# A change to a kernel

A Trainium2 kernel in raw Bass. Each change is traced through the code before it is run; then its result is given, and at the end why.

## The inputs

From the reference program:

~~~python
D_MODEL = 1024
BATCH = 1
SEQ = 1024
DEPTH = 2
DEC_BATCH = 8
DEC_SEQ = 8
PAST_LEN = 512
PAGE_SIZE = 128
N_EVEN = (DEPTH + 1) // 2
N_ODD = DEPTH // 2
N_HEADS = 8
HEAD_DIM = 64
N_KV_HEADS = 2
KV_GROUP = N_HEADS // N_KV_HEADS
D_ATTN = N_HEADS * HEAD_DIM
D_KV = N_KV_HEADS * HEAD_DIM
N_IDX_HEADS = 8
D_IDX = 64
TOPK_MAX = 256
Q_BLOCK = 128
ROPE_THETA = 10000.0
POOL_WINDOWS = (2, 4, 8, 16)
N_POOL_GROUPS = 4
D_POOL = D_MODEL // 2
D_POOL_GROUP = D_POOL // N_POOL_GROUPS
POOL_BUF = 15
D_IN_EVEN = D_ATTN + 2 * D_KV + N_IDX_HEADS * D_IDX + D_IDX + N_IDX_HEADS + D_POOL
D_OUT_EVEN = D_ATTN + D_POOL
D_SGU = D_MODEL
N_SGU_HEADS = 8
D_SGU_HEAD = D_SGU // N_SGU_HEADS
CHUNK = 128
D_FF = -(-8 * D_MODEL // (3 * 256)) * 256
EPS = 1e-6
kernel_name = 'hybrid_dsa_pool_gmlp_decode_step'
_drawn_inputs = setup_inputs
def setup_inputs(seed: int = 0) -> dict:
    key = jax.random.key(seed)
    ks = jax.random.split(key, 32)
    f32 = jnp.float32
    n_pages = PAST_LEN // PAGE_SIZE
    n_pool = (DEC_BATCH * n_pages * 5) // 4
    def nrm(k, shape, scale=1.0):
        return scale * jax.random.normal(k, shape, f32)
    def gain(k, shape):
        return 1.0 + 0.05 * jax.random.normal(k, shape, f32)
    page_table = jax.random.permutation(ks[6], n_pool)[:DEC_BATCH * n_pages].reshape(DEC_BATCH, n_pages).astype(jnp.int32)
    return {
        'x_prompt': nrm(ks[0], (BATCH, SEQ, D_MODEL)),
        'x_sample': nrm(ks[1], (DEC_BATCH, DEC_SEQ, D_MODEL)),
        'cache_k': nrm(ks[2], (N_EVEN, n_pool, PAGE_SIZE, N_KV_HEADS, HEAD_DIM)),
        'cache_v': nrm(ks[3], (N_EVEN, n_pool, PAGE_SIZE, N_KV_HEADS, HEAD_DIM)),
        'cache_idx_k': nrm(ks[4], (N_EVEN, n_pool, PAGE_SIZE, D_IDX)),
        'state_pool': nrm(ks[5], (N_EVEN, DEC_BATCH, POOL_BUF, D_POOL)),
        'page_table': page_table,
        'norm_mix_pre': gain(ks[7], (DEPTH, D_MODEL)),
        'norm_mix_post': gain(ks[8], (DEPTH, D_MODEL)),
        'norm_ffn_pre': gain(ks[9], (DEPTH, D_MODEL)),
        'norm_ffn_post': gain(ks[10], (DEPTH, D_MODEL)),
        'w_in_even': nrm(ks[11], (N_EVEN, D_MODEL, D_IN_EVEN), D_MODEL ** -0.5),
        'w_out_even': nrm(ks[12], (N_EVEN, D_OUT_EVEN, D_MODEL), D_OUT_EVEN ** -0.5),
        'w_pool_group': nrm(ks[13], (N_EVEN, N_POOL_GROUPS, D_POOL_GROUP, D_POOL_GROUP), D_POOL_GROUP ** -0.5),
        'pool_scale': gain(ks[14], (N_EVEN, D_POOL)),
        'w_in_odd': nrm(ks[15], (N_ODD, D_MODEL, 2 * D_SGU), D_MODEL ** -0.5),
        'sgu_norm_g': gain(ks[16], (N_ODD, D_SGU)),
        'sgu_norm_b': nrm(ks[17], (N_ODD, D_SGU), 0.02),
        'w_spatial': nrm(ks[18], (N_ODD, N_SGU_HEADS, CHUNK, CHUNK), CHUNK ** -0.5),
        'b_spatial': gain(ks[19], (N_ODD, N_SGU_HEADS, CHUNK)),
        'w_out_odd': nrm(ks[20], (N_ODD, D_SGU, D_MODEL), D_SGU ** -0.5),
        'w_ffn_gate_up': nrm(ks[21], (DEPTH, D_MODEL, 2 * D_FF), D_MODEL ** -0.5),
        'w_ffn_down': nrm(ks[22], (DEPTH, D_FF, D_MODEL), D_FF ** -0.5),
    }
def setup_inputs(seed=0):
    import zlib
    import numpy as np
    out = dict(_drawn_inputs(seed))
    spreads = {}
    factors = {'sgu_norm_b': 2.881}
    for name, (base, spread) in spreads.items():
        noise = np.random.default_rng([zlib.crc32(name.encode()), seed]).standard_normal(out[name].shape)
        drawn = base * np.exp(spread * noise) if base else spread * noise
        out[name] = __import__('jax').numpy.asarray(drawn.astype(out[name].dtype))
    for name, factor in factors.items():
        out[name] = (out[name] * factor).astype(out[name].dtype)
    return out
~~~

## The kernel

This version passes the check below. Parts that the changes do not touch are left out, as marked.

~~~python
from contextlib import ExitStack
import numpy as np
import concourse.bass as bass
from concourse import mybir
F32 = mybir.dt.float32
F32R = mybir.dt.float32r
BF16 = mybir.dt.bfloat16
I32 = mybir.dt.int32
ALU = mybir.AluOpType
ACT = mybir.ActivationFunctionType
AX = mybir.AxisListType
ds = bass.ds
P = 128
D = 1024
NB = D // P
# ... lines 16 to 20 left out
NPG = PAST // PAGE
HEADS, HD = 8, 64
# ... lines 23 to 28 left out
T = (512, 512 + NS)
# ... lines 30 to 36 left out
PGRP = 8
# ... lines 38 to 62 left out
    same = (r[:, None] // DT == r[None, :] // DT) & (r[None, :] <= r[:, None])
# ... lines 64 to 67 left out
    row, col = r[:, None, None], r[None, None, :]
# ... lines 69 to 104 left out
    for ph in out:
        ph.c0, ph.win = chunk, list(win)
        ph.base = {k: v for k, v in freed.items()}
        ph.prev = [(prev.free[p], freed[prev.free[p], p]) if prev else None for p in (0, 1)]
        ph.hb = FH * gus + 1
        gus += ph.name == "gu"
        ph.off = chunk % 2
# ... lines 112 to 116 left out
        ph.end = {k: v for k, v in freed.items()}
# ... lines 118 to 122 left out
def wait(eng, sem, value):
    if isinstance(value, int):
        if value > 0:
            eng.wait_ge(sem, value)
        return
    eng.wait_ge(sem, value)
    eng.nop(nofuse=True)
def build_kernel(nc, ins, outs):
# ... lines 131 to 134 left out
    with ExitStack() as ctx:
        start = (nc.sbuf_base + 63) // 64 * 64
        cursor = [start]
        def place(name, shape, dt, at=None):
            size = 2 if dt == BF16 else 4
            n = size * int(np.prod(shape[1:]))
            if at is None:
                at = cursor[0]
# ... lines 143 to 145 left out
        X, x_at = place("resid", [P, NB, T[1]], F32)
# ... lines 147 to 149 left out
        WR, _ = place("w_raw", [P, 2, FH * P], F32)
        WH, _ = place("w_hi", [P, 2, FH * P], F32R)
        WL, _ = place("w_lo", [P, 2, FH * P], F32R)
        KT, kt_at = place("keys_t", [P, SEQ + NS], F32)
        IKT, _ = place("idx_keys_t", [P, SEQ + NS], F32)
        VN, _ = place("values", [P, 9, P], F32)
        IW, _ = place("idx_weights", [P, 9, 8], F32)
        SB, sb_at = place("scores1", [P, 3328 + KCOL + 8], F32)
        SA, sa_at = place("scores0", [P, 896], F32)
        SQ, sq_at = place("squares", [P, 2, T[1]], F32)
        TT, tt_at = place("temps", [P, 2, T[1]], F32)
        SS, _ = place("square_sums", [P, 5 * P], F32)
        RT, _ = place("root_rstd", [P, 2, 5], F32)
        CT, ct_at = place("constants", [P, NKEEP], F32)
        GC, _ = place("gains", [P, 84], F32)
        IDB, _ = place("ident_bf16", [P, P], BF16)
        MCB, _ = place("causal_bf16", [P, P], BF16)
        IWT, _ = place("idx_weights_t", [8, NS], F32)
        M8, _ = place("top8", [P, 5, 8], F32)
        NSUM, _ = place("square_totals", [P, 4], F32)
        MX, _ = place("row_stats", [P, 4, 16], F32)
        PGT, _ = place("pages", [1, DB * NPG], I32)
        T16, _ = place("first_windows", [P, 16], F32)
        ZERO, _ = place("zero_columns", [P, 16], F32)
        RB1, eb_at = place("root_of_input1", [P, T[1]], F32)
        EB, _ = place("spread_bf16", [NS, DB, NS], BF16, eb_at)
# ... lines 176 to 192 left out
        IKN = over("idx_keys_rows", [P, 5, HD], F32, h_at, 6944)
        XN = over("x_rows", [P, 5, D], F32, h_at, 7552)
        GN = over("gain_rows", [84, P], F32, h_at, 0)
# ... lines 196 to 248 left out
        PS = ctx.enter_context(nc.psum_tensor("psum", [P, 8, 512], F32))
        PSF = PS[:].rearrange("p b n -> p (b n)")
# ... lines 251 to 255 left out
        def const(name, rows=P):
            a, b = CN[name]
            return CT[0:rows, a:b]
        IDENT, ONES, TRIL = const("ident"), const("ones"), const("tril")
        sems = {}
        def S(name):
            if name not in sems:
                sems[name] = ctx.enter_context(nc.semaphore(name))
            return sems[name]
# ... lines 265 to 282 left out
        ROW_BANK = (6, 4)
        LAST_BANK = (4, 0, 2, 6, 4)
# ... lines 285 to 336 left out
        GAIN_POST = ((G_MIX_POST, 0), (G_FFN_POST, 0), (G_MIX_POST, 1), (G_FFN_POST, 1))
        GAIN_PRE = ((G_FFN_PRE, 0), (G_MIX_PRE, 1), (G_FFN_PRE, 1))
        OUT_AT = ((0, 1), (2,), (3,), (4,), (5,), (6,), (7,), (), ())
        GU_AT = ((1, 2, 3, 5, 6, 7, 9, 10), (1, 2, 3, 4, 5, 6, 7, 8))
# ... lines 341 to 377 left out
        def logits(x, t, rows=P):
# ... lines 379 to 388 left out
        def _(sp):
# ... lines 390 to 458 left out
            def in_stage(g):
                ph = phase("in", g)
                rows = slice(512 * g, 512 * g + 512)
# ... lines 462 to 698 left out
        def _(pe):
            def chunk(ph, i, p, x_hi, x_lo, ready=None, passed=None, order=None):
# ... lines 701 to 711 left out
                for k in order:
                    if ready:
                        ready(k)
                    at = slice(P * k, P * k + P)
# ... lines 716 to 735 left out
            def first_pair(ph, split, m=None, pre=None, root_at=None):
                g = ph.g
                for p in (0, 1):
# ... lines 739 to 742 left out
                    wait(pe, S(f"free_{e}{p}"), ph.base[e, p])
                def products(k, p, parts):
                    at = slice(P * k, P * k + P)
# ... lines 746 to 751 left out
                def squares(k):
# ... lines 753 to 756 left out
                    if k < NB - 1:
                        j = (3, 5, 6).index(k)
                        pe.wait_ge(S("sq_two"), PAIRS * m + j + 1)
                        add_sums(even_square(2 * j, g), g).then_inc(S("sq_used"), 1)
# ... lines 761 to 764 left out
                    close_sums().then_inc(S("n_sum"), 1)
# ... lines 766 to 820 left out
            def hidden_post(g, s):
# ... lines 822 to 826 left out
                mm.then_inc(S("n_sum"), 1)
# ... lines 828 to 830 left out
            def hidden_pre(g, s):
# ... lines 832 to 835 left out
                mm.then_inc(S("n_sum"), 1)
# ... lines 837 to 847 left out
            def open_sums():
                pe.matmul(PS[:, 7, 0:10], ONES, ZERO[:, 0:10], start=True, stop=False)
            def add_sums(src, g):
                for k, lo, w in tiles(g):
                    mm = pe.matmul(PS[0:w, 7, 2 * k:2 * k + 1], src[:, lo:lo + w], ONES[:, 0:1], start=False, stop=False)
                return mm
            def close_sums():
                return pe.matmul(PS[:, 7, 0:10], ONES, ZERO[:, 0:10], start=False, stop=True)
            def hold(n):
                for _ in range(n):
                    pe.matmul(PS[:, 0, 0:256], IDENT, CT[:, 0:256], start=True, stop=True)
            def block_sums(mp, g, idle=0):
                open_sums()
                pe.wait_ge(S("ss_p"), 7 * (mp + 1))
                add_sums(SS, g)
                hold(idle)
                pe.wait_ge(S("sq_p"), 8 * mp + NB)
                add_sums(SQ[:, 1, :], g)
                close_sums().then_inc(S("n_sum"), 1)
            def spread(r, g):
                pe.wait_ge(S("n_rc"), r + 1)
                for k, lo, w in tiles(g):
                    mm = pe.matmul(PSF[:, 4 * 512 + lo:4 * 512 + lo + w], RT[0:w, 1, k:k + 1].to_broadcast([w, P]),
# ... lines 871 to 884 stand in the diff
                n = X_BLOCKS[i]
                if i == 0:
                    pe.wait_ge(S("x_in"), 144)
                if i >= 2:
                    pe.wait_ge(S("xt_cp"), 8 + i - 1)
                for k in range(4):
                    mm = pe.transpose(PS[:, 1 + 2 * (i % 2), P * k:P * k + P], XN[:, k, P * n:P * n + P], IDENT)
                mm.then_inc(S("xt_ps"), 1)
            def next_sample():
                for n in range(NB):
                    mm = pe.transpose(PS[:, 5, NS * n:NS * n + NS], XN[0:NS, 4, P * n:P * n + P], IDENT[0:NS, 0:NS])
                mm.then_inc(S("xt_ps"), 1)
            def next_sums():
                pe.wait_ge(S("ss_p"), 14)
                pe.wait_ge(S("ss_s"), 2)
# ... lines 900 to 908 stand in the diff
                c0, off = 512 * g, ph.off
                own, other = 4 + 2 * off, 6 - 2 * off
                def pooled(pg):
                    pe.wait_ge(S("pool_d"), 4 * g + pg + 1)
                    if pg == 0:
                        pe.wait_ge(S("wp_in"), 16)
                        pe.wait_ge(S("iw_rows"), g + 1)
                    elif pg == 1:
                        pe.wait_ge(S("nat_a"), 3 * g + 1)
# ... lines 918 to 921 left out
                    for b, lo, hi in halves(g):
                        mm = pe.matmul(PS[:, (own if pg % 2 else other) + b, 0:hi - lo], WPG[:, pg, :], PD[:, pg % 2, lo:hi], start=True, stop=True)
                    mm.then_inc(S("pool_mm"), 1)
                def opening():
                    LATE = 3
                    def block(local, k):
                        p = ph.slot(local)
                        if k == 0:
# ... lines 930 to 932 left out
                            wait(pe, S(f"free_a{p}"), ph.base["a", p])
                        for w, x in ((WH, a_hi), (WH, a_lo), (WL, a_hi)):
                            for b, lo, hi in halves(g):
                                mm = pe.matmul(PS[:, 2 * p + b, 0:hi - lo], w[:, p, P * k:P * k + P], x(k)[:, lo:hi],
# ... lines 937 to 946 left out
                for local in range(2, 15):
                    chunk(ph, local // 2, ph.slot(local), a_hi, a_lo)
                    if local == 2:
                        pe.wait_ge(S("rope_out"), 10 * g + 1)
                        rows_of(KT[:, c0:c0 + T[g]], P, own, g, IDENT)
# ... lines 952 to 961 stand in the diff
                    if local == 6:
                        pooled(2)
                    if local == 8:
                        pooled(3)
                    if g == 0:
# ... lines 967 to 972 left out
                if g:
                    pe.wait_ge(S("free_a0"), ph.end["a", 0])
                    for pg in range(4):
                        pe.transpose(PS[0:BUF, 0, P * pg:P * pg + P], XPE[:, pg, 512:512 + BUF], IDENT)
                    pe.wait_ge(S("xs_cp"), 1)
                    for pg in range(4):
                        mm = pe.transpose(PS[0:NS, 1, P * pg:P * pg + P], GXS[:, pg, :], IDENT)
                    mm.then_inc(S("xp_ps"), 1)
                pe.wait_ge(S(f"free_a{off}"), ph.end["a", off])
                rows_of(SQ[:, off, 0:T[g]], P, 2 * off, g, IDENT)
# ... lines 983 to 1025 left out
            def index_sample(q):
# ... lines 1027 to 1032 left out
                if step == 1:
                    if b:
                        mix(b - 1)
                    else:
                        pe.wait_ge(S("nat_a"), 6)
# ... lines 1038 to 1092 left out
            def attend_sample():
                pe.wait_ge(S("pt_lo"), kbase(8, 0))
                pe.wait_ge(S("exp"), 64)
                def turn(b):
                    q, at = divmod(NPG * b, PGRP)
# ... lines 1098 to 1109 left out
                def values(b):
                    q, at = divmod(NPG * b, PGRP)
# ... lines 1112 to 1222 left out
            def resid_rows():
                for k in range(5):
# ... lines 1225 to 1228 left out
                    turned_rows(X, k, ROW_BANK[k % 2], 0, NB).then_inc(S("y_ps"), 1)
            def last_rows():
# ... lines 1231 to 1233 left out
                pe.wait_ge(S("ss_p"), 7 * (mp + 1))
# ... lines 1235 to 1237 left out
                pe.wait_ge(S("sq_p"), 8 * mp + NB)
                add_sums(SQ[:, 1, :], 1)
                close_sums().then_inc(S("n_sum"), 1)
# ... lines 1241 to 1250 left out
            def first_resid(k):
# ... lines 1252 to 1256 left out
                for n in range(NB):
                    mm = pe.transpose(PS[:, 4 + n // 4, P * (n % 4):P * (n % 4) + P], XG[:, n, P * k:P * k + P], IDENT)
                mm.then_inc(S("y_ps"), 1)
            def first_mixed(k):
                if k == 0:
                    pe.wait_ge(S("x_t"), 8 * post_at(0, 3) + NB)
                    pe.wait_ge(S("n_rt"), r_at("post", 0, 3) + 1)
                else:
                    pe.wait_ge(S("y_cp"), 2 * k)
                for n in range(NB):
                    mm = pe.transpose(PS[:, 6 + n // 4, P * (n % 4):P * (n % 4) + P], YG[:, n, P * k:P * k + P], IDENT)
# ... lines 1268 to 1275 stand in the diff
                pe.transpose(PS[:, 7, P * pg:P * pg + DB * BUF], SPN[:, P * pg:P * pg + P],
                             IDENT[0:DB * BUF, 0:DB * BUF]).then_inc(S("setup_pe"), 1)
            in_stage(0)
            index(0)
            pe.wait_ge(S("idx_r"), 16)
            spread(1, 1)
            pe.wait_ge(S("nat_a"), 3)
# ... lines 1283 to 1325 left out
            rows = {(0, 6): lambda: hidden_post(0, 3)}
# ... lines 1327 to 1339 left out
        def _(act):
            def hi_part(ph, i, p):
                wait(act, S(f"w_in{p}"), ph.win[p] + 16 * ph.nd * (i + 1))
                n = ph.kt * P
                act.activation(WH[:, p, 0:n], WR[:, p, 0:n], ACT.Copy).then_inc(S("w_hi"), 1)
# ... lines 1345 to 1369 left out
            def warm(func):
                wait(act, S("warm"), warmed[0])
                warmed[0] += 1
                act.activation(MX[0:1, 3, 0:1], const("ident")[0:1, 0:1], func).then_inc(S("warm"), 1)
            def root(r, g):
                act.wait_ge(S("n_sum"), r + 1)
                for lo, hi, w in ((0, 4, P), (4, 5, NS)):
                    if lo < NT[g]:
                        ins_ = act.activation(RT[0:w, 0, lo:hi], PS[0:w, 7, 2 * lo:2 * hi].rearrange("p (k a) -> p k a", a=2)[:, :, 0],
                                              ACT.Sqrt, scale=1.0 / D, bias=EPS)
                ins_.then_inc(S("n_rt"), 1)
            def kept_root(r):
                act.wait_ge(S("ns_cp"), 1)
                act.activation(RT[:, 0, 0:4], NSUM[:], ACT.Sqrt, scale=1.0 / D, bias=EPS).then_inc(S("n_rt"), 1)
            def hidden_block(g, s, n):
                m = 8 * pre_at(g, s)
                base, layer = GAIN_PRE[s]
                act.wait_ge(S("x_new"), m + n + 1)
                act.activation(operand(g, s)[:, 0, n, 0:T[g]], x_home(g, s, n), ACT.Identity, scale=gain(base, layer, n)).then_inc(S("a_hi"), 1)
                if (g, s) == (1, 0) and n >= 2:
                    act.wait_ge(S("a_lo"), 8 * a_at_(g, s) + n - 1)
                act.activation(z_home(g, s, n), x_home(g, s, n), ACT.Identity, scale=gain(base, layer, n)).then_inc(S("z_in"), 1)
# ... lines 1392 to 1394 left out
            def keep_root(g, s):
                act.wait_ge(S("n_b"), spread_at("pre", g, s) + 1)
                act.activation(RB[g][:, 0:T[g]], PSF[:, 2048:2048 + T[g]], ACT.Copy).then_inc(S("rb"), 1)
            def split(a, n, g):
                act.wait_ge(S("a_t"), 8 * (a if a < 2 else 2 + g) + n + 1)
                act.activation(AR[:, 0, n, 0:T[g]], TT[:, n % 2, 0:T[g]], ACT.Copy).then_inc(S("a_hi"), 1)
            def load_x():
# ... lines 1402 to 1413 stand in the diff
                act.wait_ge(S("xt_cp"), 8 + i + 1)
                if i >= 2:
                    act.wait_ge(S("ss_p"), 7 + max(1, i - 2))
                act.activation(SQX[i % 2][:], Y[:, X_BLOCKS[i], 0:512], ACT.Square).then_inc(S("sq_p"), 1)
            def next_sample():
                act.wait_ge(S("xt_cp"), 17)
                act.wait_ge(S("pool_out0"), 16)
                act.activation(SQS[:], Y[:, :, 512:T[1]], ACT.Square).then_inc(S("ss_s"), 1)
            def index_queries(g, u):
                k = IDX_T[g][u - IDX_U[g][0]] - 4 * g
                wait(act, S("idx_mm"), 8 * (u - 1))
                for half in range(2):
                    r = slice(64 * half, 64 * half + 64)
                    act.activation(IQS[r, u % 2, 4 * half:4 * half + 4, :], IQ[r, :, P * k:P * k + P], ACT.Copy).then_inc(S("iq_hi"), 1)
            def in_stage(g):
                ph = phase("in", g)
                off = ph.off
                def pooled_hi(pg):
# ... lines 1432 to 1435 left out
                    act.activation(hv(PHL[pg][:, 0, 0:T[g]], g), aux(off if pg % 2 else 1 - off, g), ACT.Identity,
                                   scale=GC[:, G_POOL + pg:G_POOL + pg + 1]).then_inc(S("pool_hi"), 1)
                def swap_halves(local, r, p):
                    act.wait_ge(S(f"free_a{p}"), ph.base["a", p] + local // 2 + 1)
# ... lines 1440 to 1447 left out
                def rows(dst, width, value, bank, t0):
                    act.wait_ge(S("nat"), value)
                    for lo, hi, w in ((0, 4, P), (4, 5, NS)):
                        if lo < NT[g]:
                            src = PSF[0:w, 512 * bank + P * lo:512 * bank + P * hi].rearrange("p (k d) -> p k d", d=P)
                            ins_ = act.activation(dst[0:w, t0 + lo:t0 + hi, :], src[:, :, 0:width], ACT.Copy)
                    ins_.then_inc(S("nat_a"), 1)
                for local in range(15):
# ... lines 1456 to 1462 left out
                    else:
                        n = 512 * (g + 1)
                        act.activation(IKS[:, 0, 0:n], IKT[:, 0:n], ACT.Copy).then_inc(S("ik_hi"), 1)
                        index_queries(g, IDX_U[g][0])
                    if 2 <= local < 6:
                        pg = local - 2
                        act.wait_ge(S("halo"), g + 1)
                        if g == 0:
                            act.activation(XPE[:, pg, BUF:BUF + 512], PS[:, 2 * p, :], ACT.Copy).then_inc(free, 1)
                        else:
                            act.activation(XPE[:, pg, BUF:BUF + 288], PS[:, 2 * p, 0:288], ACT.Copy)
                            act.activation(XPE[:, pg, BUF + 288:BUF + 512], PS[:, 2 * p + 1, 0:224], ACT.Copy)
                            dst = XPE[:, pg, BUF + 512:EXT].rearrange("p (b r) -> p b r", b=DB)[:, :, BUF:]
                            act.activation(dst, PS[:, 2 * p + 1, 224:288].rearrange("p (b t) -> p b t", b=DB), ACT.Copy).then_inc(free, 1)
                    else:
# ... lines 1478 to 1481 left out
                        if local == 7:
                            act.wait_ge(S("nat"), 4 * g + 3)
                            act.wait_ge(S("iw_rows"), g + 1)
                        act.activation(hv(SQ[:, p, 0:T[g]], g), lin(p, g), ACT.Copy).then_inc(free, 1)
# ... lines 1486 to 1488 left out
                            pooled_hi(3)
                        if local < 14:
                            swap_halves(local, r, p)
                    if local == 2:
                        if g:
                            act.wait_ge(S("kv_out"), 16 * 12)
                        rows(KN, P, 4 * g + 1, 4 + 2 * off, 0)
                    if local == 3:
                        rows(IKN, HD, 4 * g + 2, 6 - 2 * off, 0)
                    if local == 4:
                        pooled_hi(0)
                    if local == 5:
                        pooled_hi(1)
                    if g == 0:
                        for i in X_AT.get(local, ()):
                            next_square(i)
                        if local == 13:
                            next_sample()
                if g == 0:
                    root(1, 1)
                if g:
                    act.wait_ge(S("xp_ps"), 1)
                    act.activation(XNS[0:BUF, 0, :], PS[0:BUF, 0, :], ACT.Copy)
                    act.activation(XNS[0:NS, 1, :], PS[0:NS, 1, :], ACT.Copy).then_inc(S("xp_rows"), 1)
                rows(VN, P, 4 * g + 4, 2 * off, 4 * g)
            def index(g):
                ph = phase("in", g)
                act.wait_ge(S("pool_out2"), 16 * (g + 1))
                for u, t in zip(IDX_U[g], IDX_T[g]):
                    m = P * (t + 1)
                    k = 1 if m <= 512 else 2
                    for h in range(8):
                        act.wait_ge(S("idx_mm"), 8 * u + h + 1)
                        wait(act, S("s_acc"), 8 * u + h - 1)
                        act.activation(R[g][:, h % 2, 0:m].rearrange("p (c n) -> p c n", c=k),
                                       PS[:, 4 + 2 * (h % 2):4 + 2 * (h % 2) + k, 0:m // k],
                                       ACT.Relu, scale=HD ** -0.5).then_inc(S("idx_r"), 1)
# ... lines 1526 to 1544 left out
            def index_sample(q):
                b, step = divmod(q, 4)
                if step == 0:
                    act.wait_ge(S("ikt_ps"), b + 1)
                    wait(act, S("rel_mm"), b if b > 1 else 0)
                    act.activation(IKTB[b % 2][:], PS[:, 0, :], ACT.Copy).then_inc(S("ikt_cp"), 1)
                if b == 0 and step < 2:
                    sample_queries(2 * step)
                if b == 0 and step == 2:
                    act.wait_ge(S("rel_mm"), 1)
                    act.activation(flat(RN[:]), PS[0:NS, 2, :], ACT.Relu, scale=HD ** -0.5).then_inc(S("rs"), 1)
                if step == 3:
                    act.wait_ge(S("rel_mm"), b + 2)
                    wait(act, S("mix_mm"), b if b > 1 else 0)
                    act.activation(RS[:, b % 2, :], PS[0:NS, 2, :], ACT.Relu, scale=HD ** -0.5).then_inc(S("rs"), 1)
            def split_keys(g):
# ... lines 1561 to 1565 left out
                for kv in range(2):
                    for r in range(2):
                        act.activation(KS[64 * r:64 * r + 64, kv, 0, 0:n], KT[64 * kv:64 * kv + 64, 0:n], ACT.Copy).then_inc(S("ks_hi"), 1)
                    if g:
                        queries(4, kv)
                act.activation(VS[:, 0, 0:4 * (g + 1), :], VN[:, 0:4 * (g + 1), :], ACT.Copy).then_inc(S("ks_hi"), 1)
            def queries(t, half):
# ... lines 1573 to 1576 left out
                act.activation(QST[r, 4 * half:4 * half + 4, :], QR[r, :, :], ACT.Copy).then_inc(S("qst_hi"), 1)
# ... lines 1578 to 1587 left out
            def attend(g):
# ... lines 1589 to 1602 left out
                for kind, t, z, kk in items(g):
# ... lines 1604 to 1614 left out
                    elif kind == "tr":
# ... lines 1616 to 1618 left out
                        act.activation(PT[:, kc % 2, 0, :], PS[:, 4 + kc % 2, :], ACT.Copy).then_inc(S("pt_hi"), 1)
# ... lines 1620 to 1623 left out
                    elif kind == "o":
                        act.wait_ge(S("pv_mm"), kbase(t, z) + t + 1)
                        at = slice(P * (t - 4 * g), P * (t - 4 * g) + P)
                        act.activation(AR[64 * z:64 * z + 64, 0, 0:4, at],
                                       PS[64 * z:64 * z + 64, 6 + z, :].rearrange("p (j q) -> p j q", j=4), ACT.Copy).then_inc(S("o_hi"), 1)
# ... lines 1629 to 1675 left out
            def down(ph, mp):
# ... lines 1677 to 1684 left out
                def last(i, p):
                    n = 2 * i + p
                    second(i, p)
                    act.wait_ge(S("sq_p"), 8 * mp + n + 1)
# ... lines 1689 to 1702 left out
            def post(g, s):
# ... lines 1704 to 1708 left out
                base, layer = GAIN_PRE[s]
                for n in range(NB):
                    act.wait_ge(S("x_new"), 8 * m + n + 1)
                    act.activation(AR[:, 0, n, 0:T[g]], X[:, n, 0:T[g]], ACT.Identity, scale=gain(base, layer, n)).then_inc(S("a_hi"), 1)
                    act.activation(Y[:, n, 0:T[g]], X[:, n, 0:T[g]], ACT.Identity, scale=gain(base, layer, n)).then_inc(S("z_in"), 1)
# ... lines 1714 to 1719 left out
                    act.activation(odd_square(n, g) if n % 2 else even_square(n, g), X[:, n, 0:T[g]], ACT.Square).then_inc(S("sq_m"), 1)
# ... lines 1721 to 1725 left out
                if g and s == 2:
                    for k, _, w in tiles(1):
                        bank = ROW_BANK[k % 2]
                        act.wait_ge(S("y_ps"), 8 + k + 1)
                        act.activation(XR[0:w, k, :], PSF[0:w, 512 * bank:512 * bank + D], ACT.Copy).then_inc(S("y_cp"), 1)
            def gate(g):
# ... lines 1732 to 1741 left out
                def take(i, p):
                    wait(act, S(f"free_d{p}"), ph.base["d", p] + i + 1)
# ... lines 1744 to 1761 left out
                act.activation(WM8T[:].rearrange("p g s -> p (g s)"), PS[0:NS, 6, :], ACT.Copy).then_inc(S("wmt"), 1)
                ph = phase("u", g)
                def rows(k):
                    w = tiles(g)[k][2]
                    act.wait_ge(S("vr_ps"), NT[0] * g + k + 1)
                    act.activation(ZN[0:w, k, :], PSF[0:w, 2048 + 1024 * (k % 2):3072 + 1024 * (k % 2)], ACT.Copy,
                                   accum_out=MX[0:w, 0, k:k + 1]).then_inc(S("vr_a"), 1)
# ... lines 1769 to 1782 left out
                def gated_hi(n):
# ... lines 1784 to 1786 left out
                    act.activation(AG[:, 0, n, 0:T[g]], U[:, n, 0:T[g]], ACT.Copy).then_inc(S("a_hi"), 1)
                rows(0)
                for local in range(8):
# ... lines 1790 to 1795 left out
                    act.wait_ge(S(f"free_d{p}"), ph.base["d", p] + local // 2 + 1)
                    act.activation(U[:, local, 0:T[g]], U[:, local, 0:T[g]], ACT.Gelu).then_inc(S("u_gelu"), 1)
                    if local == 0:
                        rows(1)
                        spreads(0)
                        rows(2)
                    if local == 1:
                        spreads(1)
                        rows(3)
                        spreads(2)
                        if g:
                            rows(4)
                    if local == 2:
                        for k in range(3, NT[g]):
                            spreads(k)
                        deviation()
                    if local == 6:
                        for n in range(6):
# ... lines 1814 to 1821 stand in the diff
                act.activation(XPE[:, pg, BUF + 512:EXT].rearrange("p (b r) -> p b r", b=DB)[:, :, 0:BUF],
                               PS[:, 7, P * pg:P * pg + DB * BUF].rearrange("p (b r) -> p b r", b=DB), ACT.Copy).then_inc(S("setup_a"), 1)
            in_stage(0)
            index(0)
            for n in range(NB):
# ... lines 1827 to 1829 left out
            def out_aside(c):
                for n in OUT_AT[c + 1]:
                    hidden_block(0, 1, n)
                if c == 6:
                    root(r_at("pre", 0, 1), 0)
                if c == 7:
                    keep_root(0, 1)
            def oo_aside(c):
                if c == 1:
                    root(r_at("pre", 1, 0), 1)
                if c == 3:
                    keep_root(1, 0)
            def channel_aside(g, s):
                at = GU_AT[1 - g]
                def aside(c):
# ... lines 1845 to 1848 left out
                    for n in range(NB):
                        if at[n] + GU_LAG == c:
# ... lines 1851 to 1895 left out
        def _(pool):
# ... lines 1897 to 1954 left out
            def channel_aside(g, s):
                at = GU_AT[1 - g]
# ... lines 1957 to 1975 left out
            def index(g):
# ... lines 1977 to 1979 left out
                for u, t in zip(IDX_U[g], IDX_T[g]):
                    at = slice(P * (t - 4 * g), P * (t - 4 * g) + P)
# ... lines 1982 to 2093 left out
        def _(dve):
            def sum_zero(z):
                dve.memset(SS[:], 0.0).then_inc(S("ss_zero"), 1)
            def add_square(mp, n, p, g, z):
                wait(dve, S("sq_p"), 8 * mp + n + 1)
                wait(dve, S("ss_p"), 7 * mp + n)
                dve.wait_ge(S("ss_zero"), z + 1)
                dve.tensor_tensor(SS[:, 0:T[g]], SS[:, 0:T[g]], SQ[:, p, 0:T[g]], ALU.add).then_inc(S("ss_p"), 1)
            def add_block(ready, done, count, n, g):
                dve.wait_ge(S(ready), count + n + 1)
                if n:
                    dve.wait_ge(S(done), count + n)
                    dve.tensor_tensor(SS[:, 0:T[g]], SS[:, 0:T[g]], SQ[:, n % 2, 0:T[g]], ALU.add).then_inc(S(done), 1)
                else:
                    dve.tensor_copy(SS[:, 0:T[g]], SQ[:, 0, 0:T[g]]).then_inc(S(done), 1)
# ... lines 2109 to 2111 left out
            def spread(g):
                return PSF[:, 2048:2048 + T[g]]
# ... lines 2114 to 2116 left out
                return PS[:, 5:7, P:P + HALF[1][1]]
            def split(a, g, src, base, layer):
                for n in range(NB):
                    wait(dve, S("a_lo"), 8 * a + n - 1)
                    dve.scalar_tensor_tensor(out=TT[:, n % 2, 0:T[g]], in0=src[:, n, 0:T[g]], scalar=gain(base, layer, n),
# ... lines 2122 to 2130 stand in the diff
            def next_block(i):
                n = X_BLOCKS[i]
                dve.wait_ge(S("xt_ps"), 8 + i + 1)
                if n < 2:
                    dve.wait_ge(S("pool_out2"), 16)
# ... lines 2136 to 2139 left out
                dve.tensor_copy(Y[:, n, 0:512], PS[:, 1 + 2 * (i % 2), :]).then_inc(S("xt_cp"), 1)
                if i >= 2:
                    next_sum(i - 1)
            def next_sum(i):
                dve.wait_ge(S("sq_p"), 8 + i + 1)
                if i == 1:
                    dve.tensor_tensor(SS[:, 0:512], SQX[0][:], SQX[1][:], ALU.add).then_inc(S("ss_p"), 1)
                else:
                    dve.wait_ge(S("ss_p"), 7 + i - 1)
                    dve.tensor_tensor(SS[:, 0:512], SS[:, 0:512], SQX[i % 2][:], ALU.add).then_inc(S("ss_p"), 1)
            def next_sample():
                dve.wait_ge(S("xt_ps"), 17)
                dve.tensor_copy(Y[:, :, 512:T[1]], PS[:, 5, :].rearrange("p (n t) -> p n t", t=NS)).then_inc(S("xt_cp"), 1)
                next_sum(NB - 1)
                dve.wait_ge(S("ss_s"), 1)
                dve.tensor_reduce(SS[:, 512:T[1]], SQS[:].rearrange("p n t -> p t n"), AX.X, ALU.add).then_inc(S("ss_s"), 1)
            def next_split():
                dve.wait_ge(S("n_b"), 2)
                dve.wait_ge(S("xt_cp"), 17)
# ... lines 2159 to 2179 left out
            def in_stage(g):
                ph = phase("in", g)
                off = ph.off
# ... lines 2183 to 2185 left out
                def pool_windows(pg):
# ... lines 2187 to 2190 left out
                    dve.wait_ge(S(f"free_a{a}"), ph.base["a", a] + 2 + pg // 2)
# ... lines 2192 to 2194 left out
                    base = sum((q + 2 + (1 if g == 0 else 0)) for q in range(pg)) + (0 if g == 0 else 18)
                    step = 1
                    count = base
                    wait(dve, S("win"), base)
# ... lines 2199 to 2232 left out
                def pool_lo(pg):
                    dve.wait_ge(S("pool_hi"), 4 * g + pg + 1)
                    dve.scalar_tensor_tensor(out=hv(PHL[pg][:, 1, 0:T[g]], g), in0=aux(off if pg % 2 else 1 - off, g),
                                             scalar=GC[:, G_POOL + pg:G_POOL + pg + 1],
                                             in1=hv(PHL[pg][:, 0, 0:T[g]], g).bitcast(F32), op0=ALU.mult, op1=ALU.subtract).then_inc(S("pool_lo"), 1)
                def rotate(local):
                    r, p = 10 * g + (local if local < 2 else local - 4), ph.slot(local)
                    rows = slice(0, HD if local == 1 else P)
# ... lines 2241 to 2243 left out
                    sw, t2 = aux(p, g)[rows], hv(TT[rows, p, 0:T[g]], g)
                    dve.tensor_tensor(sw, sw, hv(RP[rows, 1, 0:T[g]], g), ALU.mult).then_inc(S("rope_t1"), 1)
                    dve.wait_ge(S("rope_t1"), r + 1)
                    dve.wait_ge(S("rope_t2"), r + 1)
                    at = slice(512 * g, 512 * g + T[g])
                    if local == 1:
                        dve.tensor_tensor(hv(IKT[HD:P, at], g), sw, t2, ALU.add)
                    if local < 2:
                        dst = (KT[:, at], IKT[0:HD, at])[local]
# ... lines 2253 to 2256 left out
                        if j < 2:
                            dve.wait_ge(S("pool_mm"), 4 * g + 4)
                        else:
                            dve.wait_ge(S(f"q_out{j % 2}"), 16 * (2 * g + 1))
                        dst = QT[:, j % 2, 0:T[g]]
                    dve.tensor_tensor(hv(dst, g), sw, t2, ALU.add).then_inc(S("rope_out"), 1)
                def weights_rows():
                    dve.wait_ge(S("nat"), 4 * g + 3)
# ... lines 2265 to 2271 stand in the diff
                extra = {0: 3, 1: 2, 2: 2, 3: 1, 4: 0, 5: 0, 6: 2, 7: 3, 8: 2, 9: 3, 10: 3, 11: 3, 12: 4, 13: 4}
                for local in range(14):
                    if local < 2 or local >= 6:
                        if local == 6:
                            pool_lo(2)
# ... lines 2277 to 2283 stand in the diff
                    if 2 <= local < 6:
                        pool_windows(local - 2)
                    if local == 4:
                        pool_lo(0)
                    if local == 5 and g:
# ... lines 2289 to 2365 left out
            def attend(g):
# ... lines 2367 to 2389 left out
                for kind, t, z, kk in items(g):
# ... lines 2391 to 2396 left out
                    if kind == "qk":
# ... lines 2398 to 2406 left out
                        dve.tensor_scalar(MX[:, 1, c], MX[:, 0, c], -(HD ** -0.5), None, ALU.mult).then_inc(S("nm"), 1)
# ... lines 2408 to 2426 left out
                    elif kind == "o":
                        dve.wait_ge(S("o_hi"), 2 * t + z + 1)
                        r = slice(64 * z, 64 * z + 64)
                        at = slice(P * (t - 4 * g), P * (t - 4 * g) + P)
# ... lines 2431 to 2436 left out
            def attend_sample():
# ... lines 2438 to 2448 left out
                for half in range(2):
                    r = slice(64 * half, 64 * half + 64)
                    for j in range(4):
                        at = AR[r, 0, j, 512:T[1]].rearrange("p (b t) -> p b t", b=DB)
# ... lines 2453 to 2461 left out
            def hidden_update(g, s, n):
                q, m = 8 * post_at(g, s), 8 * pre_at(g, s)
                base, layer = GAIN_POST[s]
# ... lines 2465 to 2587 left out
            def post(g, s):
# ... lines 2589 to 2591 left out
                if s == 3:
                    dve.wait_ge(S("n_rc"), r + 1)
                    for k, _, w in tiles(1):
                        bank = LAST_BANK[k]
# ... lines 2596 to 2602 left out
                base, layer = GAIN_POST[s]
                q, m = 8 * post_at(g, s), 8 * pre_at(g, s)
                for n in range(NB):
# ... lines 2606 to 2609 left out
                    dve.scalar_tensor_tensor(out=hv(X[:, n, 0:T[g]], g), in0=scaled(g), scalar=gain(base, layer, n),
                                             in1=hv(X[:, n, 0:T[g]], g), op0=ALU.mult, op1=ALU.add).then_inc(S("x_new"), 1)
# ... lines 2612 to 2727 left out
                dve.memset(T16[:, k:k + 1], 0.0).then_inc(S(name), 1)
            dve.wait_ge(S("c_in"), 16)
            dve.tensor_copy(IDB[:], IDENT).then_inc(S("setup_d"), 1)
            dve.tensor_scalar(MCB[:], TRIL, 1.0, -MASK, ALU.subtract, ALU.mult).then_inc(S("setup_d"), 1)
            dve.memset(RT[:], 1.0).then_inc(S("setup_d"), 1)
# ... lines 2733 to 2739 stand in the diff
            dve.wait_ge(S("setup_d"), 4)
            dve.wait_ge(S("setup_pe"), 5)
            in_stage(0)
            index(0)
            next_split()
# ... lines 2745 to 2758 left out
            def channel_aside(g, s):
                at = GU_AT[1 - g]
                def aside(c):
# ... lines 2762 to 2765 left out
                    for n in range(NB):
                        if at[n] == c:
# ... lines 2768 to 2843 left out
~~~

## The check

Each version is built for the chip and then run in the instruction-level simulator with its race detector on. The run must end, and the outputs must be finite and agree with the reference within bounds. A version can fail by a data race, a semaphore race, a deadlock, NaN or inf, wrong values, a read of memory that it has not written, or a refusal by the build. The simulator fills memory that was never written with NaN and refuses most reads of bytes that still belong to an earlier tile.

## Change 1, to the kernel above

~~~diff
--- before.py
+++ after.py
@@ -871,14 +871,26 @@
                                    IDENT[0:w, 0:w], start=True, stop=True)
                 mm.then_inc(S("n_b"), 1)
             def load_x():
+                def sums(n):
+                    pe.wait_ge(S("sq_p"), n + 1)
+                    mm = add_sums(SQ[:, n % 2, :], 0)
+                    if n < NB - 1:
+                        mm.then_inc(S("ss_p"), 1)
                 pe.wait_ge(S("x_in"), 64)
+                open_sums()
                 for n in range(NB):
-                    wait(pe, S("xt_cp"), n - 1)
+                    wait(pe, S("xt_cp"), n - 3)
                     for k, lo, w in tiles(0):
-                        mm = pe.transpose(PSF[:, 1024 * (n % 2) + lo:1024 * (n % 2) + lo + w],
-                                          XN[0:w, k, P * n:P * n + P], IDENT[0:w, 0:w])
+                        mm = pe.transpose(PS[:, n % 4, lo:lo + w], XN[0:w, k, P * n:P * n + P], IDENT[0:w, 0:w])
                     mm.then_inc(S("xt_ps"), 1)
-                block_sums(0, 0)
+                    if n == 1:
+                        pe.wait_ge(S("g_in"), 16 * 7)
+                        pe.transpose(PS[:, 6, 0:84], GN[:], IDENT[0:84, 0:84]).then_inc(S("setup_pe"), 1)
+                    if n >= 2:
+                        sums(n - 2)
+                sums(NB - 2)
+                sums(NB - 1)
+                close_sums().then_inc(S("n_sum"), 1)
                 spread(0, 0)
                 pe.wait_ge(S("xt_cp"), 8)
             def next_block(i):
@@ -900,9 +912,10 @@
                 for k, lo, w in tiles(1):
                     mm = pe.matmul(PS[0:w, 7, 2 * k:2 * k + 1], SS[:, lo:lo + w], ONES[:, 0:1], start=True, stop=True)
                 mm.then_inc(S("n_sum"), 1)
-            def rows_of(src, rows, bank, g, idn):
+            def rows_of(src, rows, bank, g, idn, first=0):
                 for k, lo, w in tiles(g):
-                    mm = pe.transpose(PSF[0:w, bank * 512 + P * k:bank * 512 + P * k + rows], src[:, lo:lo + w], idn)
+                    at = bank * 512 + P * k + first
+                    mm = pe.transpose(PSF[0:w, at:at + rows], src[:, lo:lo + w], idn)
                 mm.then_inc(S("nat"), 1)
             def in_stage(g):
                 ph = phase("in", g)
@@ -952,10 +965,10 @@
                     if local == 3:
                         pe.wait_ge(S("rope_out"), 10 * g + 2)
                         rows_of(IKT[0:HD, c0:c0 + T[g]], HD, other, g, IDENT[0:HD, 0:HD])
+                        pe.wait_ge(S(f"free_a{1 - off}"), ph.base["a", 1 - off] + 1)
+                        rows_of(SQ[HD:P, 1 - off, 0:T[g]], HD, other, g, IDENT[HD:P, HD:P], HD)
                     if local == 4:
                         pe.wait_ge(S("nat_a"), 3 * g + 2)
-                        pe.wait_ge(S(f"free_a{1 - off}"), ph.base["a", 1 - off] + 1)
-                        rows_of(SQ[HD:P, 1 - off, 0:T[g]], HD, other, g, IDENT[HD:P, HD:P])
                         pooled(0)
                     if local == 5:
                         pooled(1)
@@ -1268,8 +1281,6 @@
                 mm.then_inc(S("y_ps"), 1)
             pe.wait_ge(S("c_in"), 16)
             pe.wait_ge(S("zero"), 1)
-            pe.wait_ge(S("g_in"), 16 * 7)
-            pe.transpose(PS[:, 6, 0:84], GN[:], IDENT[0:84, 0:84]).then_inc(S("setup_pe"), 1)
             load_x()
             pe.wait_ge(S("s_in"), 32)
             for pg in range(4):
@@ -1402,12 +1413,14 @@
                 for n in range(NB):
                     act.wait_ge(S("xt_ps"), n + 1)
                     wait(act, S("ss_p"), n - 1)
-                    src = PSF[:, 1024 * (n % 2):1024 * (n % 2) + 512]
+                    src = PS[:, n % 4, :]
                     act.activation(SQ[:, n % 2, 0:512], src, ACT.Square).then_inc(S("sq_p"), 1)
-                    act.activation(X[:, n, 0:512], src, ACT.Copy).then_inc(S("xt_cp"), 1)
+                    if n == 2:
+                        act.wait_ge(S("setup_pe"), 1)
+                        act.activation(GC[:], PS[:, 6, 0:84], ACT.Copy).then_inc(S("setup_a"), 1)
+                root(0, 0)
                 for p in (0, 1):
                     hi_part(phase("in", 0), 0, p)
-                root(0, 0)
                 for n in range(NB):
                     split(0, n, 0)
             def next_square(i):
@@ -1814,8 +1827,8 @@
                             gated_hi(n)
                 gated_hi(6)
                 gated_hi(7)
-            act.wait_ge(S("setup_pe"), 1)
-            act.activation(GC[:], PS[:, 6, 0:84], ACT.Copy).then_inc(S("setup_a"), 1)
+            act.wait_ge(S("c_in"), 16)
+            warm(ACT.Sqrt)
             load_x()
             act.wait_ge(S("setup_pe"), 5)
             for pg in range(4):
@@ -2122,9 +2135,11 @@
                                              in1=spread(g), op0=ALU.mult, op1=ALU.mult).then_inc(S("a_t"), 1)
             def load_x():
                 sum_zero(0)
-                for n in range(NB - 1):
-                    add_square(0, n, n % 2, 0, 0)
+                for n in range(NB):
+                    dve.wait_ge(S("sq_p"), n + 1)
+                    dve.tensor_copy(X[:, n, 0:512], PS[:, n % 4, :]).then_inc(S("xt_cp"), 1)
                 inverse(0, 0)
+                dve.wait_ge(S("setup_a"), 1)
                 dve.wait_ge(S("n_b"), 1)
                 dve.wait_ge(S("xt_cp"), 8)
                 split(0, 0, X, G_MIX_PRE, 0)
@@ -2265,7 +2280,7 @@
                     for lo, hi, w in ((0, 4, P), (4, 5, NS)):
                         if lo < NT[g]:
                             src = PSF[0:w, 512 * (6 - 2 * off) + P * lo:512 * (6 - 2 * off) + P * hi].rearrange("p (k d) -> p k d", d=P)
-                            ins_ = dve.tensor_scalar(IW[0:w, 4 * g + lo:4 * g + hi, :], src[:, :, 0:8], 8 ** -0.5, None, ALU.mult)
+                            ins_ = dve.tensor_scalar(IW[0:w, 4 * g + lo:4 * g + hi, :], src[:, :, HD:HD + 8], 8 ** -0.5, None, ALU.mult)
                     if g:
                         ins_ = dve.tensor_copy(IWT[:], SQ[HD:HD + 8, 1 - off, 512:T[1]])
                     ins_.then_inc(S("iw_rows"), 1)
@@ -2277,7 +2292,7 @@
                         if local == 8:
                             pool_lo(3)
                         rotate(local)
-                    if local == 4:
+                    if local == 3:
                         weights_rows()
                     if local == 5:
                         pool_lo(1)
@@ -2733,7 +2748,6 @@
             dve.memset(XPE[:, :, 0:BUF], 0.0).then_inc(S("halo"), 1)
             dve.memset(ZERO[:], 0.0).then_inc(S("zero"), 1)
             dve.wait_ge(S("setup_d"), 3)
-            dve.wait_ge(S("setup_a"), 1)
             load_x()
             dve.wait_ge(S("s_in"), 32)
             dve.tensor_copy(EB[:].rearrange("p b c -> p (b c)"), EM[0:NS, :]).then_inc(S("setup_d"), 1)
~~~

### Trace

1. Hunks in order.
- PE `load_x`: the square sums move to PE per block (`sums(n)`), blocks go to `PS[:, n % 4]`, the gain transpose into bank 6 sits at n == 1, and `ss_p` is now incremented by PE.
- `rows_of` gains a column offset `first`.
- PE `in_stage`: the index-weight rows move from local 4 to local 3, at columns 64..127 of bank `other`, ahead of the `nat_a` wait.
- PE setup: the old gain transpose is removed.
- ACT `load_x`: the source bank changes, the X copy goes, the GC copy is at n == 2, and `root` runs before `hi_part`.
- ACT setup: `c_in` wait plus `warm(ACT.Sqrt)`.
- DVE `load_x`: copies X and increments `xt_cp`; the `setup_a` wait moves.
- DVE `weights_rows`: reads columns 64..71 and runs at local 3.
- DVE setup: the `setup_a` wait is removed.

2. Do banks 0 to 3 get reused safely? PE at n = 0..3 has no wait above zero. At n = 4 it waits `xt_cp` 1, at n = 7 `xt_cp` 4. DVE increments `xt_cp` after `dve.wait_ge(S("sq_p"), n + 1)` and its copy of bank n % 4. So `xt_cp` 1 means that both the ACT square and the DVE copy of block 0 are over before block 4 is written. ACT and DVE never read one bank together here: DVE starts on block n only after the ACT square of n, while ACT goes on to bank (n+1) % 4. Closed.

3. SQ slots. ACT at n waits `ss_p` n − 1. At n = 2 that is 1, from `sums(0)`, issued by PE after block 2's transposes; at n = 7 it is 6, from `sums(5)`, which read slot 1. `sums(6)` gives the seventh increment and `sums(7)` gives none, so `ss_p` ends at 7 and later waits at `7 * (mp + 1)` and `8 + i` style values keep their base. PE `sums(n)` waits `sq_p` n + 1, which ACT can produce since the needed `xt_ps` precedes it on PE. No cycle is formed at n = 2, 4 or 7.

4. Can DVE's later `ss_p` increments mix with PE's? `next_sum` runs after `inverse(0, 0)` and the `n_b` wait; `n_b` 1 follows `spread`, which PE issues after `close_sums`. All seven are in by then. `xt_cp` now comes from DVE alone, both before and after 8.

5. Accumulation in bank 7. `open_sums()` starts columns 0:10 on all partitions, the middle matmuls use `start=False`, and the transposes between go to banks 0 to 3 and 6. The Trainium skill on PSUM limits a first matmul's clearing to the bank it writes, so the partial sums keep their bits. The four SPN transposes reuse bank 7 only after `spread(0, 0)`, which waits `n_rc` 1, after the root. That is sound.

6. Gains. PE waits `g_in` 112, transposes into bank 6 and raises `setup_pe` to 1. ACT at n == 2 waits for that, writes GC and raises `setup_a` to 1. DVE waits `setup_a` before `split` reads `gain`. The four later `setup_pe` increments still end at 5. Nothing else printed uses bank 6 at this time.

7. The RT memset against `root`'s write: DVE waits `setup_d` 3 before `load_x`, and `n_sum` depends on its `xt_cp`. `warm` reads `ident` after `c_in` 16 and writes `MX[0:1, 3, 0:1]`; any setup write of MX in the left-out lines cannot be judged. `hi_part` after `root` only delays `w_hi`, and nothing that `root` waits for needs it. X is written and then read on DVE past `xt_cp` 8. The SS memset has no wait of its own now; DVE is a strict FIFO and the waits of step 4 follow later DVE completions.

8. Index-weight rows, g = 0, `off` = `chunk % 2`; `other = 6 - 2 * off`. At local 3 PE runs `rows_of(IKT[0:HD, ...], HD, other, ...)`: columns 0..63, 128..191, 256..319, 384..447 of that bank, and `nat` becomes 2. It then waits only `free_a{1 - off}` at base + 1, and runs the second `rows_of` with `first=HD`: columns 64..127, 192..255 and so on of the same bank; `nat` becomes 3. No address is shared. What holds ACT away from the bank meanwhile?

9. ACT at local 3 runs `rows(IKN, HD, 4 * g + 2, 6 - 2 * off, 0)`, whose wait is `nat` ≥ 2. It may therefore read this bank, all 128 partitions, from the moment the first group ends. PE's remaining wait is for the free of local 1's slot, which ACT gave with its SQ copy at local 1, two locals earlier. That wait holds nothing back. So ACT's reads of the bank and PE's four transposes into it have no order either way. The removed line order, with `pe.wait_ge(S("nat_a"), 3 * g + 2)` ahead of the second group, supplied that order; it now stands at local 4.

10. Does disjoint addressing excuse it? The Trainium skill's PSUM page says that two engines on one bank × quadrant at once raise a collision, whether the bytes are shared or the columns disjoint, and that colliding readers mostly get wrong data. Partitions 0 to 127 are common to both, so every quadrant is hit.

11. A second pair: DVE `weights_rows` at local 3 waits `nat` 3 and reads columns 64..71 of the same bank. ACT's IKN read waits `nat` 2 and signals `nat_a`, which DVE does not wait for in the printed lines. Formerly `nat` 3 followed `nat_a` 2. ACT read and DVE read are now unordered on one bank too, and the page counts read against read. For g = 1 both pairs recur over two banks with `nat` 6 and 7.

12. Otherwise at local 3: `IW` reads `src[:, :, HD:HD + 8]`, the bytes the second group wrote. `pooled(0)` at local 4 overwrites the bank after `nat_a` 3g + 2 and `iw_rows` g + 1, so both readers are done. DVE's wait on `nat` 4g + 3 depends on PE local 3, which needs `rope_out` 10g + 2 from `rotate(1)`, earlier on DVE. No deadlock there.

13. Weighing: the values and counts trace clean, and the load phase is well ordered. The fault that stands is the unordered PE write and ACT read of bank `other` in the first `in_stage`, with the ACT and DVE reads behind it. A detector that looks only at addresses would let it by, which leaves some chance of a pass. The forecast is a PSUM bank conflict reported as a race.

Verdict before the run: it fails with a data race (chance of passing: 35 in 100).

### Result

The version failed with a data race.

~~~text
PsumBankConflict: PSUM bank conflict (core 0): PE WRITE(psum) and the earlier PE WRITE(psum) both use PSUM bank 6, partitions 0-31, and nothing orders them: the earlier instruction is PE instruction #179 and engine PE is only synchronized with PE instructions through #123. PSUM collision: two Tensor Engine matmuls from different row tiles (stationary operands at SBUF partitions 0 and 64, tiling mode 64x128) write the same PSUM bank quadrant (partitions 0-127 and 0-127) without ordering. The PE array runs different row tiles of one tiling mode concurrently; on trn2 this is NRT error 1004 (PSUM_COLLISION) at 4 or more fp32 columns per matmul and silently wrong sums at 1-2 columns.
Prior Instruction I-2306 :  PE Matmult out=[dt.float32@psum_set+3456:[[4096, 128], [1, 64]]] in=[dt.float32@constants_66_set:[[1280, 64], [1, 64]], dt.float32@idx_keys_t_57_set+384:[[1088, 64], [1, 128]]] start_tensor_calc=True stop_tensor_calc=True is_transpose=True tile_size=(64, 128) tile_position=(0, 0)  update:S[nat]++1
Current Instruction I-2308 :  PE Matmult wait:S[free_a1]>=1 out=[dt.float32@psum_set+3136:[[4096, 128], [1, 64]]] in=[dt.float32@constants_66_set+81984:[[1280, 64], [1, 64]], dt.float32@squares_62_set+74304:[[1152, 64], [1, 128]]] start_tensor_calc=True stop_tensor_calc=True is_transpose=True tile_size=(64, 128) tile_position=(64, 0) 
~~~

## Trying a fix

The message names two PE writes to bank 6 at local 3. The earlier transposes `IKT[0:HD, ...]`, row tile 0; the current one transposes `SQ[HD:P, ...]`, row tile 64, and waits only for `free_a1`. Step 8 looked only at addresses: disjoint columns do not excuse two row tiles in one bank. The old `nat_a` wait ordered them through ACT's read; the change moved the second group ahead of it. Steps 9 and 11 found the PE/ACT and ACT/DVE pairs that the same move left open. A repair must supply one row tile and order three users. At local 1 DVE writes the same `sw` plus `t2` into `IKT[HD:P, at]`, so the keys can come from partition 64. ACT then waits for `nat` 4g + 3, and DVE for `nat_a` 3g + 2. A PE wait between the groups would also serve, but would give up the side-by-side write.

~~~diff
--- before.py
+++ after.py
@@ -965,5 +965,5 @@
                     if local == 3:
                         pe.wait_ge(S("rope_out"), 10 * g + 2)
-                        rows_of(IKT[0:HD, c0:c0 + T[g]], HD, other, g, IDENT[0:HD, 0:HD])
+                        rows_of(IKT[HD:P, c0:c0 + T[g]], HD, other, g, IDENT[HD:P, HD:P])
                         pe.wait_ge(S(f"free_a{1 - off}"), ph.base["a", 1 - off] + 1)
                         rows_of(SQ[HD:P, 1 - off, 0:T[g]], HD, other, g, IDENT[HD:P, HD:P], HD)
@@ -1508,5 +1508,5 @@
                         rows(KN, P, 4 * g + 1, 4 + 2 * off, 0)
                     if local == 3:
-                        rows(IKN, HD, 4 * g + 2, 6 - 2 * off, 0)
+                        rows(IKN, HD, 4 * g + 3, 6 - 2 * off, 0)
                     if local == 4:
                         pooled_hi(0)
@@ -2277,5 +2277,5 @@
                     dve.tensor_tensor(hv(dst, g), sw, t2, ALU.add).then_inc(S("rope_out"), 1)
                 def weights_rows():
-                    dve.wait_ge(S("nat"), 4 * g + 3)
+                    dve.wait_ge(S("nat_a"), 3 * g + 2)
                     for lo, hi, w in ((0, 4, P), (4, 5, NS)):
                         if lo < NT[g]:
~~~

Both groups now use row tile 64, where PE's queue order suffices. ACT reads after both groups, and DVE reads after ACT; `nat_a` 3g + 2 implies `nat` 4g + 3. `pooled(0)` still waits for both readers, and no count changes. The new risk is a deadlock: DVE at local 3 now needs ACT's local 3, whose left-out lines could wait on later DVE work. A fault later in the kernel could also have been hidden. Passing is likelier than not. Chance of passing: 77 in 100.

The patched version passed the check.

The run bears out the cause and shows no deadlock, so the forecast's worry over left-out lines did not come true. The first hunk cures the reported fault: both PE groups use one row tile. The other two, ACT after both groups and DVE after ACT, close the pairs of steps 9 and 11. The price is that ACT's read now waits for the second group too, and DVE's read for ACT's. The try's "must supply one row tile" is too strong, since a PE wait for `nat_a` between the groups is another way. No hunk was tested alone, and the patched version was not run on a chip.

## Why change 1 failed

Rule, from the PSUM page of the Trainium skill and the message: TensorE writes from different row tiles of one tiling mode must not share a bank × quadrant unordered.

Before the change the second group stood at local 4 behind `pe.wait_ge(S("nat_a"), 3 * g + 2)`, so ACT's read stood between the two groups.

A chip would be harmed: the page measured error 1004 for such writes at four or more columns, and here each writes 64.

The trace in hindsight. The outcome was forecast rightly, but from another pair than the one reported. Steps 8 and 9 found the right bank and the lost `nat_a` wait, yet blamed ACT reading against PE writing. Step 8 checked "No address is shared" between the two PE groups and did not ask about row tiles.

One side detail is false. Step 3 speaks of "`8 + i` style values" for `ss_p`; the code has `7 + i - 1` there, and `8 + i` belongs to `sq_p`, `xt_ps` and `xt_cp`. Step 2's "no wait above zero" holds for `xt_cp` only: PE also waits for `g_in` 112 at n == 1 and for `sq_p` 1 and 2 at n == 2 and 3.

The pairs of steps 9 and 11 are real by the printed waits, though the message does not name them. The patched version leaves neither open. Step 7's doubt about MX rests on left-out lines; the passing run raised no complaint of it.

To carry over. When a TensorE write is moved past a wait, check it against earlier TensorE writes too: if the stationary operands start in different row tiles of one tiling mode and the outputs share a bank and quadrant, the writes need an order through a wait or an explicit drain, even where columns are disjoint, unless both operands are brought to one row tile or the outputs are put in different banks or quadrants.
